# A change to a kernel

A Trainium2 kernel in raw Bass. Each change is traced through the code before it is run; then its result is given, and at the end why.

## The inputs

From the reference program:

~~~python
D_MODEL = 1024
BATCH = 1
SEQ = 256
DEPTH = 2
GRID_W = 64
MEM_LEN = 256
HEAD_DIM = 64
DA_HEADS = 4
DA_VDIM = 2 * HEAD_DIM
DA_QK = DA_HEADS * 2 * HEAD_DIM
DA_V = DA_HEADS * DA_VDIM
Q_BLOCK = 128
NA_HEADS = 8
NA_W = NA_HEADS * HEAD_DIM
NA_WIN_ROWS = 8
NA_WIN_COLS = 16
NA_QCOLS = 16
NA_KCOLS = 32
SC_W = 512
SC_K = 3
N_BRANCH = 3
BRANCH_W = 512
IN_SPLITS = (DA_QK, DA_QK, DA_V, NA_W, NA_W, NA_W, SC_W, SC_W, SC_W, N_BRANCH * D_MODEL)
IN_COLS = 7680
XA_HEADS = 4
XA_DIM = D_MODEL // XA_HEADS
D_FF = 2816
FFN_K = 3
ROPE_THETA = 10000.0
LN_EPS = 1e-5
D_MIX = D_MODEL
POOL_WIDTH = D_MIX // 4
POOL_WINDOWS = (2, 4, 8, 16)
POOL_GROUP = POOL_WIDTH // len(POOL_WINDOWS)
MOBA_WIDTH = D_MIX // 4
MOBA_HEADS = MOBA_WIDTH // HEAD_DIM
MOBA_BLOCK = 256
MOBA_TOPK = 3
MOBA_QCHUNK = 32
DIL_WIDTH = D_MIX // 4
DIL_HEADS = DIL_WIDTH // HEAD_DIM
DILATIONS = ((128, 1), (512, 4), (2048, 16))
CONV_WIDTH = D_MIX - POOL_WIDTH - MOBA_WIDTH - DIL_WIDTH
CONV_KERNEL = 31
def setup_inputs(seed=0):
    out = dict(first_inputs(seed))
    for name, value in second_inputs(seed + 1).items():
        if name != "x":
            out[name + "_2"] = value
    return out
def setup_inputs(seed=0):
    import zlib
    import numpy as np
    out = dict(_drawn_inputs(seed))
    spreads = {}
    factors = {'lam_q1': 6.622,
     'lam_q2': 4.96,
     'lam_k2': 7.276,
     'subln_g': 24.818,
     'rpb': 38.629,
     'ffn_conv_b': 8.0,
     'conv_b_2': 6.724,
     'conv_ln_b_2': 8.0}
    for name, (base, spread) in spreads.items():
        noise = np.random.default_rng([zlib.crc32(name.encode()), seed]).standard_normal(out[name].shape)
        drawn = base * np.exp(spread * noise) if base else spread * noise
        out[name] = __import__('jax').numpy.asarray(drawn.astype(out[name].dtype))
    for name, factor in factors.items():
        out[name] = (out[name] * factor).astype(out[name].dtype)
    return out
~~~

## The kernel

This version passes the check below. Parts that the changes do not touch are left out, as marked.

~~~python
import math
from contextlib import ExitStack
import numpy as np
import concourse.bass as bass
from concourse import mybir
P = 128
S = 256
D = 1024
KT = D // P
NB = KT // 2
DEPTH = 2
FF = 2816
# ... lines 13 to 20 left out
MIXER = ("cg", "ca", "qm", "km", "qd", "kd", "up", "vm", "vd")
TRI = P + S
MIXER_BANKS = {"cg": "acc0", "ca": "acc1", "qm": "acc2", "qm turned": "acc0", "km": "acc3", "km turned": "acc1",
               "qd": "acc2", "qd turned": "acc3", "kd": "acc0", "kd turned": "acc1", "up": "acc1", "vm": "acc2",
               "heads 0": "acc2", "heads 1": "acc1", "vd": "acc0", "heads 2": "out", "heads 3": "out"}
LNS = 3
# ... lines 27 to 54 left out
NC2 = 4 * 512 + 2 * TRI
class Signal:
    def __init__(self, sem, steps):
        self.sem = sem
        self.value = {k: n + 1 for n, k in enumerate(steps)}
    def at(self, key):
        return self.value[key]
class Bank:
    def __init__(self):
        self.reader = None
    def claim(self, pe, signal, key):
        if self.reader is not None:
            pe.wait_ge(self.reader[0].sem, self.reader[0].at(self.reader[1]))
        self.reader = (signal, key)
def plan():
    chunks, heads, steps = [], [], {}
    def add(kind, role, l, j=0, **more):
        chunks.append(dict(kind=kind, role=role, l=l, j=j, c=len(chunks), **more))
        return len(chunks) - 1
    def at(pos, *step):
# ... lines 75 to 80 stand in the diff
            todo.setdefault(pos, []).append(step)
        def head(kind, j, pos, last):
            h = dict(kind=kind, l=l, j=j, n=len(heads))
            heads.append(h)
            at(pos, "scores", h)
            at(pos + 1, "turn", h)
            at(pos + 2, "mix", h)
            if last:
                at(pos + 3, "back", h)
        at(base + 1, "lam", l)
        for j in range(2):
            at(add("F", "dq", l, j) + 2, "rot", chunks[-1])
            at(add("F", "dk", l, j) + 2, "rot", chunks[-1])
            add("T", "va", l, j)
        for j in range(2):
            add("F", "qb", l, j)
            add("F", "kb", l, j)
            add("T", "vb", l, j)
        for j in range(2):
            add("F", "gc", l, j)
            c = add("F", "hc", l, j)
            add("F", "gb", l, j)
            at(c + 2, "short", (l, j))
            at(c + 4, "yc", (l, j))
        for half in range(2):
            for b in range(3):
                for j in range(2):
                    add("F", "gate", l, j, half=half, b=b)
            for b in range(3):
# ... lines 110 to 130 stand in the diff
                if j == 0:
                    chunks[c]["norm"] = norm
                add("F", "fg", l, j)
            for k in {FG - 2: (), FG - 1: (FG - 3, FG - 2)}.get(j, (j - 1,)) if j else ():
                add("O", "fo", l, k)
        norm += 1
        chunks[-1]["ends"] = norm
        for j in range(4):
            head("diff", j, base + 4 + 2 * j, True)
        for j in range(8):
            head("win", j, base + 12 + j, j % 2 == 1)
        for j in range(4):
            head("xa", j, where["xq", j] + 2, True)
        order = dict(lam=-1, scores=0, rot=1, back=2, mix=3, turn=4, short=5, yc=6)
        for pos, some in todo.items():
            steps[pos] = sorted(some, key=lambda s: order[s[0]])
    norm += 1
    chunks[0]["part2"] = len(chunks)
    for l in range(DEPTH, 2 * DEPTH):
        for f in range(2):
            for j in range(FG + 1):
                if j < FG:
                    c = add("F", "sg", l, j, f=f)
                    if j == 0:
                        chunks[c]["norm"] = norm
                    add("F", "su", l, j, f=f)
# ... lines 157 to 159 left out
            chunks[-1]["ends"] = norm
            if l == DEPTH and f == 0:
                for n in range(3):
                    steps.setdefault(chunks[0]["part2"] + 3 + 2 * n, []).append(("trig", l, n))
# ... lines 164 to 166 left out
            for r, k in (("cg", "F"), ("ca", "F"), ("qm", "F"), ("km", "F"),
                         ("qd", "F"), ("kd", "F"), ("up", "T"), ("vm", "T"), ("vd", "T")):
# ... lines 169 to 173 left out
            chunks[-1]["ends"] = norm
    products = [c for c in chunks if c["kind"] != "M"]
    for n, c in enumerate(products):
        c["p"] = n
    return chunks, products, heads, steps, norm
def kernel_program(nc, xT, memT, consts, consts2, pos, par1, par2, bias, W, out):
    chunks, products, heads, steps, LAST = plan()
    END1 = 3 * DEPTH
    ctx = ExitStack()
    with ctx:
        def sb(name, shape, dt=F32, where=ctx):
            return where.enter_context(nc.sbuf_tensor(name, shape, dt))
        def sem(name):
            return ctx.enter_context(nc.semaphore(name))
        landing = ExitStack()
        raw = sb("raw", [P, RAW_RING, CH], where=landing)
        landing.close()
        wlo = sb("wlo", [P, RAW_RING, CH], F32R)
        whi = sb("whi", [P, HI_RING, CH], F32R)
        x = sb("x", [P, KT, S])
        _lead = sb("lead", [P, 48])
        xh = sb("xh", [P, KT, S], F32R)
        xl = sb("xl", [P, KT, S], F32R)
# ... lines 197 to 208 left out
        lnreg = ExitStack()
        sq = sb("sq", [P, 2, 512], where=lnreg)
        acc = sb("acc", [P, 512], where=lnreg)
        cen = sb("cen", [P, 2, 512], where=lnreg)
        lnreg.close()
        logit = sb("logit", [P, 2, 2, S])
        ew = sb("ew", [P, 4, S])
# ... lines 216 to 255 stand in the diff
        _skip4 = sb("skip_mem", [P, 24 * 256], where=oxs)
# ... lines 257 to 263 stand in the diff
        fth = sb("fth", [P, 512], where=ff)
        fp = sb("fp", [P, 512], where=ff)
# ... lines 266 to 282 stand in the diff
        yc2 = sb("yc2", [P, 2, S], where=ff)
        _lead_z = sb("lead_z", [P, 96], where=ff)
        zh = sb("zh", [P, KT, S], F32R, ff)
        zl = sb("zl", [P, KT, S], F32R, ff)
        ff.close()
# ... lines 288 to 298 left out
        poolm = cc[:, 0:2048].rearrange("p (t g s) -> p t g s", t=2, g=4)
        biasc = cc[:, 2048:2048 + 2 * TRI].rearrange("p (b s) -> p b s", b=2)
# ... lines 301 to 304 left out
        for c in chunks:
# ... lines 306 to 313 left out
            elif c["kind"] in ("F", "T"):
# ... lines 315 to 322 left out
            for name, what, *_ in steps.get(c["c"], []):
# ... lines 324 to 326 left out
                if name == "mix" and c["kind"] in ("F", "T"):
                    mix_bank[what["n"]] = (f"acc{turn % 4}", accM[:, turn % 4, :])
                    turn += 1
                elif name == "mix":
# ... lines 331 to 334 left out
        for c in chunks:
            for name, what, *more in steps.get(c["c"], []):
                key = what["n"] if isinstance(what, dict) and "n" in what else what["c"] if isinstance(what, dict) \
                    else what
                stage.setdefault(name, []).append(key)
# ... lines 340 to 344 left out
        def await_split(engine, c):
            engine.wait_ge(split_lo.sem, split_lo.at(c))
        used = sig("used", [c["c"] for c in products if "ends" not in c])
        ACT_TAKES = ("dq", "dk", "va", "qb", "kb", "vb", "gb", "gc", "gate", "xk", "xv", "xq", "fu", "fg")
# ... lines 349 to 351 left out
        def finished(c):
            return (obank, (c["ends"], NB - 1)) if "ends" in c else (used, c["c"])
        def await_chunk(engine, c):
            signal, key = finished(c)
            engine.wait_ge(signal.sem, signal.at(key))
# ... lines 357 to 363 left out
        def gain(n, k):
            if n == END1 + 1:
                return c0[:, C0["first_g"][0] + k:C0["first_g"][0] + k + 1]
            return col("norm_g", ((n - END1 - 1) % 3) * KT + k, 1, P2)
        def taker(c):
            if c["role"] in MIXER:
# ... lines 370 to 375 stand in the diff
        obank = sig("obank", [(n, b) for n in ended for b in range(NB)])
        resid = sig("resid", [(n, b) for n in ended for b in range(NB)])
        squared = sig("squared", [(n, b) for n in norms for b in range(NB)])
# ... lines 379 to 405 left out
        for c in chunks:
            for name, what, *_ in steps.get(c["c"], []):
                if (name == "scores" and what["kind"] == "diff") or (name == "mix" and what["kind"] != "diff"):
# ... lines 409 to 417 left out
        mixed = sig("mixed", stage["mix"])
        oscaled = sig("oscaled", stage["mix"])
        o2 = sig("o2", [n for n in stage["mix"] if hs[n]["kind"] == "diff"])
        omean = sig("omean", [n for n in stage["mix"] if hs[n]["kind"] == "diff"])
        oroot = sig("oroot", [n for n in stage["mix"] if hs[n]["kind"] == "diff"])
        backed = sig("backed", stage["back"])
        back_hi = sig("back_hi", stage["back"])
        back_lo = sig("back_lo", stage["back"])
# ... lines 426 to 445 left out
        mix_moved = sig("mix_moved", [(l, r) for l in L2 for r in ("up", "vm", "vd")])
# ... lines 447 to 481 left out
        by_role = {}
        for c in chunks:
            by_role.setdefault((c["role"], c["l"]), []).append(c)
        part2_from = by_role["sg", DEPTH][0]["c"]
# ... lines 486 to 506 left out
        def lead(pos):
            return pos + LEAD - 1 if pos < len(chunks) and "ends" in chunks[pos] else pos + LEAD
        def layer_of(c):
            return c["l"] % DEPTH
        def unpack(t, c):
            v = t[:, hi_slot(c) if t is whi else raw_slot(c), :]
# ... lines 513 to 516 left out
            return v.rearrange("p (k n) -> p k n", k=KT)
# ... lines 518 to 534 left out
        def _(sp):
# ... lines 536 to 539 left out
            for c in chunks:
                r = raw_slot(c)
                if c["c"] >= RAW_RING:
                    old = chunks[c["c"] - RAW_RING]
                    if old["kind"] == "M":
                        await_split(sp, old["c"])
                    else:
                        await_chunk(sp, old)
                src = memT if c["kind"] == "M" else W[c["p"]]
                sp.dma_start(raw[:, r, :], src).then_inc(landed[r], 16)
                for n in wins:
                    if c["c"] == by_role["dq", hs[n]["l"]][0]["c"] + 12 + hs[n]["j"]:
# ... lines 552 to 560 left out
        def _(pool):
# ... lines 562 to 571 left out
            def norm(n):
# ... lines 573 to 580 left out
                if n == LNS:
                    pool.wait_ge(xnew.sem, xnew.at((n, NB - 1)))
                    pool.dma_start(par[:, 0:NP1], par1[1]).then_inc(par_in, 16)
                if n == END1 - 1:
                    last = by_role["xo", DEPTH - 1][-1]
                    await_chunk(pool, last)
                    pool.dma_start(cc[:, :], consts2).then_inc(cc_in, 16)
# ... lines 588 to 595 left out
            for c in chunks:
                for name, what, *more in steps.get(c["c"], []):
                    if name == "mix" and what["kind"] == "diff":
                        pool.wait_ge(omean.sem, omean.at(what["n"]))
                        nc.gpsimd.tensor_tensor(ort, oms, mhalf, ALU.pow).then_inc(oroot.sem, 1)
                    if name == "short":
                        pool.wait_ge(short_summed.sem, short_summed.at(what))
                        pool.wait_ge(act_took.sem, act_took.at(by_role["gb", what[0]][what[1]]["c"]))
                        nc.gpsimd.tensor_tensor(cv[:, :, :], cv[:, :, :], gbv[:, :, :], ALU.mult)\
# ... lines 605 to 608 left out
                if "ends" in c:
                    norm(c["ends"])
                    if c["ends"] == END1:
                        norm(END1 + 1)
        @block.scalar
        def _(act):
            BEFORE_SPLIT = ("scores", "rot", "back", "mix", "yc", "lam")
            def split(c):
                n = c["c"]
                act.wait_ge(landed[raw_slot(c)], 16 * (n // RAW_RING + 1))
                if c["kind"] == "M":
                    act.wait_ge(used.sem, used.at(c["after"]))
# ... lines 621 to 627 left out
            def split_at(pos):
                while splits[0] <= min(pos, len(chunks) - 1):
                    splits[0] += 1
                    split(chunks[splits[0] - 1])
# ... lines 632 to 643 left out
            def norm(n, between=None, late=None):
# ... lines 645 to 649 left out
                        if b >= 1:
                            square(n, b - 1)
                    square(n, NB - 1)
                else:
# ... lines 654 to 660 stand in the diff
                if n == 0:
                    act.wait_ge(c0_in, 16)
                elif n == LAST:
                    pass
                else:
                    act.wait_ge(par_in, 16 * (1 + (n > LNS)))
                if late:
                    late()
                for b in range(NB):
                    act.wait_ge(centred.sem, centred.at((n, b)))
                    for m in range(2):
# ... lines 672 to 676 left out
                        else:
                            if n == 0:
                                g, bb = (c0[:, C0[q][0] + k:C0[q][0] + k + 1] for q in ("emb_g", "emb_b"))
                            else:
                                g, bb = (col(q, ((n - 1) % 3) * KT + k) for q in ("ln_g", "ln_b"))
                            ins = nc.scalar.activation(x[:, k, :], src, ACT.Identity, bias=bb, scale=g)
                    ins.then_inc(xnew.sem, 1)
                    if n in fed:
                        act.wait_ge(xnew.sem, xnew.at((n, b)))
                        nc.scalar.activation(xh[:, 2 * b:2 * b + 2, :], x[:, 2 * b:2 * b + 2, :], ACT.Copy)\
                            .then_inc(xhi.sem, 1)
# ... lines 688 to 694 stand in the diff
                nc.scalar.activation(dst, bank_ap, ACT.Copy).then_inc(act_took.sem, 1)
            def take(c, pos):
                r, j, l = c["role"], c["j"], c["l"]
                if "ends" in c:
                    if c["role"] == "sd" and c["f"] == 0:
# ... lines 700 to 706 stand in the diff
                src = banks_of[c["c"]] if c["kind"] not in ("O", "M") else None
                pair = src.rearrange("p (m s) -> p m s", m=2) if c["kind"] in ("F", "T") else None
                if r in ("dq", "dk"):
                    if j == 1:
                        act.wait_ge(roped.sem, roped.at(by_role[r, l][0]["c"]))
                    copy_out(rraw[:, (r == "dk") * 1, :], c, src)
                elif r in ("va", "vb"):
                    copy_out((va if r == "va" else vb)[:, :, j * S:(j + 1) * S], c, pair)
                elif r in ("qb", "kb"):
                    copy_out((qb if r == "qb" else kb)[:, 2 * j:2 * j + 2, :], c, pair)
                elif r in ("gb", "gc"):
                    if j == 1 and r == "gb":
                        act.wait_ge(yc_sum.sem, yc_sum.at((l, 0)))
                    if j == 1 and r == "gc":
                        act.wait_ge(dve_took.sem, dve_took.at(by_role["hc", l][0]["c"]))
                    copy_out((gbv if r == "gb" else gcv)[:, :, :], c, pair)
                elif r == "gate":
                    if c["half"] == 1:
                        old = [b for b in by_role["branch", l] if b["half"] == 0 and b["b"] == c["b"]][0]
                        act.wait_ge(dve_took.sem, dve_took.at(old["c"]))
                    act.wait_ge(used.sem, used.at(c["c"]))
                    nc.scalar.activation(gates[:, c["b"], 2 * j:2 * j + 2, :], pair, ACT.Tanh, scale=0.5)\
                        .then_inc(act_took.sem, 1)
                elif r == "branch" and c["b"] == 2:
                    key = (layer_of(c), c["half"])
                    act.wait_ge(merged.sem, merged.at(key))
                    nc.scalar.activation(mh[:, 4 * c["half"]:4 * c["half"] + 4, :], macc[:, :, :], ACT.Copy,
                                         scale=0.5).then_inc(merged_hi.sem, 1)
                elif r == "xk":
                    copy_out(kx[:, 2 * j:2 * j + 2, :], c, pair)
                elif r == "xv":
                    copy_out(vx[:, :, j * S:(j + 1) * S], c, pair)
                elif r == "xq":
# ... lines 740 to 742 left out
                elif r == "fg":
                    copy_out(fgp[:, j % 2, :, 1:S + 1], c, pair)
                    split_at(lead(pos))
# ... lines 746 to 749 left out
                elif r == "sg":
                    if j == 0:
                        split_at(lead(pos) - 1)
                    act.wait_ge(dve_took.sem, dve_took.at(c["c"]))
                    nc.scalar.activation(fth[:, :], fa[:, :], ACT.Tanh, scale=0.5).then_inc(f_tanh.sem, 1)
                elif r == "su":
                    if j:
                        split_at(lead(pos))
                        hidden(c)
                    else:
                        hidden(c)
                        split_at(lead(pos))
                    return True
                return False
            def hidden(c):
                j = c["j"]
                if (j >= 2):
                    down = by_role["fo" if c["role"] == "fg" else "sd", c["l"]]
# ... lines 768 to 772 left out
            def step(name, what, part=0):
                if name == "yc":
                    j = what[1]
                    act.wait_ge(yc_sum.sem, yc_sum.at(what))
                    nc.scalar.activation(yh[:, 2, 2 * j:2 * j + 2, :], cv[:, :, :], ACT.Copy)\
# ... lines 778 to 781 left out
                elif name == "scores":
                    n, kind = what["n"], what["kind"]
                    scale = 0.125 if kind == "diff" else 1.0 if kind != "xa" else 0.0625
# ... lines 785 to 787 left out
                    for i in range(4 if kind == "diff" else 2):
                        if kind == "diff":
                            src = scoreP[:, i // 2, (i % 2) * S:(i % 2 + 1) * S]
                        elif kind == "xa":
# ... lines 792 to 802 left out
                elif name == "mix" and what["kind"] == "diff":
# ... lines 804 to 810 left out
                elif name == "back":
                    n, kind, j = what["n"], what["kind"], what["j"]
                    act.wait_ge(backed.sem, backed.at(n))
                    if kind == "xa":
# ... lines 815 to 821 left out
                elif name == "trig" and part == 2:
                    act.wait_ge(angled, 1)
                    nc.scalar.activation(cs2[:, :, :], angle[:, :, :], ACT.Sin).then_inc(tabled, 1)
            def move_tokens(c):
# ... lines 826 to 829 left out
                for t in range(2):
                    dst = up[:, t, :] if r == "up" else v2[:, t, (r == "vd") * S:(r == "vd") * S + S]
# ... lines 832 to 851 left out
            def keep_pool(l):
                act.wait_ge(pool_done.sem, pool_done.at(l))
                nc.scalar.activation(pooled[:, :, :].rearrange("p a b -> p (a b)"), outP[:, :], ACT.Copy)\
# ... lines 855 to 880 left out
            def mixer(l):
# ... lines 882 to 887 left out
                split_next(m["up"])
# ... lines 889 to 895 left out
                move_tokens(m["up"])
# ... lines 897 to 924 left out
            norm(0, late=lambda: split_at(0))
            split_at(LEAD - 1)
            for c in chunks:
# ... lines 928 to 934 left out
                for name, what, *more in steps.get(pos, []):
                    if name not in BEFORE_SPLIT and not split_done:
                        split_at(lead(pos))
                        split_done = True
                    step(name, what, *more)
                if not split_done:
                    split_at(lead(pos))
            take(chunks[-1], len(chunks))
        @block.tensor
        def _(pe):
# ... lines 945 to 951 left out
            def norm_stats(n):
                outB.claim(pe, varied, n)
                if n <= END1:
                    turnB.claim(pe, ysums, n)
                    for k in range(KT):
                        if k % 2 == 0:
                            await_x(pe, n, k // 2)
                        ins = mm(turnP[:, 0:S], ones[:, :], x[:, k, :], k == 0, k == KT - 1)
                    ins.then_inc(ystats.sem, 1)
                for signal, key, src in ((summed, (n, NB - 2), accq), (squared, (n, NB - 1), sq[:, (NB - 1) % 2, :])):
                    pe.wait_ge(signal.sem, signal.at(key))
                    for h in range(2):
                        ins = mm(outP[:, 0:S], ones[:, :], src[:, h * S:(h + 1) * S], signal is summed and h == 0,
                                 signal is squared and h == 1)
# ... lines 966 to 978 left out
            def product(c, hooks, k0=0, k1=KT):
                r, kind = c["role"], c["kind"]
                if kind == "M":
                    return
                if k0 == 0:
                    await_split(pe, c["c"])
                hi, lo = unpack(whi, c), unpack(wlo, c)
                a_hi, a_lo = (mh, ml) if r == "mo" else (oh, ol) if r == "xo" else (zh, zl) if r == "wo" \
                    else (memh, meml) if r in ("xk", "xv") else (xh, xl)
# ... lines 988 to 995 stand in the diff
                    dst = banks_of[c["c"]]
                    for k in range(k0, k1):
                        for fn in hooks.get(k, []):
                            fn()
                        if c.get("norm") is not None and k % 2 == 0:
                            xlo = xlo2 if c["norm"] > END1 else xlo1 if k else xlo0
                            pe.wait_ge(xlo.sem, xlo.at((c["norm"], k // 2)))
                        for m in range(2):
                            first, last = k == 0 and m == 0, k == KT - 1
                            o = dst[:, m * S:(m + 1) * S]
                            if kind == "F":
# ... lines 1007 to 1015 left out
                    if k1 == KT:
# ... lines 1017 to 1038 left out
                else:
                    n = next(d["ends"] for d in chunks[c["c"]:] if "ends" in d)
                    group = [d for d in by_role[r, c["l"]] if d.get("f") == c.get("f")]
# ... lines 1042 to 1044 left out
                    elif r == "mo":
                        pe.wait_ge(merged_lo.sem, merged_lo.at((c["l"], j // 2)))
                    elif r == "xo":
                        h = [h["n"] for h in heads if h["kind"] == "xa" and h["l"] == c["l"] and h["j"] == j][0]
                        pe.wait_ge(back_lo.sem, back_lo.at(h))
                    elif r == "fo":
                        pe.wait_ge(f_lo.sem, f_lo.at(by_role["fg", c["l"]][j]["c"]))
                    elif r == "sd":
                        g = [d for d in by_role["su", c["l"]] if d["f"] == c["f"] and d["j"] == j][0]
# ... lines 1054 to 1060 left out
                    first, last = c is group[0], c is group[-1]
# ... lines 1062 to 1076 left out
                    if not last and k1 == KT:
                        ins.then_inc(used.sem, 1)
            def step(name, what):
# ... lines 1080 to 1085 left out
                elif name == "scores":
                    n, kind, j = what["n"], what["kind"], what["j"]
                    if kind == "diff":
                        for i in range(2):
                            scoreB[i].claim(pe, expd, n)
                        pe.wait_ge(roped.sem, roped.at(by_role["dk", what["l"]][j // 2]["c"]))
                        for i in range(4):
                            mp, t = i // 2, i % 2
                            rows = slice(64 * mp, 64 * mp + 64)
                            ins = mm(scoreP[:, mp, t * S:(t + 1) * S], qr[rows, j, t * P:(t + 1) * P],
                                     kr[rows, j, :], True)
                    elif kind == "xa":
                        scoreB[j % 2].claim(pe, expd, n)
                        for r in ("xq", "xk"):
                            c = [c for c in by_role[r, what["l"]] if c["j"] == j][0]
                            pe.wait_ge(act_took.sem, act_took.at(c["c"]))
                        for t in range(2):
                            for k in range(2):
                                ins = mm(scoreP[:, j % 2, t * S:(t + 1) * S], qx[:, j % 2, k, t * P:(t + 1) * P],
                                         kx[:, 2 * j + k, :], k == 0, k == 1)
                    else:
# ... lines 1107 to 1109 left out
                        pe.wait_ge(act_took.sem, act_took.at(by_role["kb", what["l"]][j // 4]["c"]))
# ... lines 1111 to 1127 left out
                elif name == "mix":
# ... lines 1129 to 1131 left out
                    w = {"diff": P, "xa": S}.get(kind, 64)
                    v, c = {"diff": (va, by_role.get(("va", l))), "win": (vb, by_role.get(("vb", l))),
                            "xa": (vx, by_role.get(("xv", l)))}[kind]
                    v0 = w * j
                    c = c[{"diff": j // 2, "win": j // 4, "xa": 0}[kind]]
                    if kind == "xa":
                        c = [d for d in by_role["xv", l] if d["j"] == j][0]
# ... lines 1139 to 1144 left out
                elif name == "back":
# ... lines 1146 to 1148 left out
                    for d in range(2 if kind == "xa" else 1):
# ... lines 1150 to 1159 left out
            def scores(l, i):
# ... lines 1161 to 1165 left out
                for t in range(2):
                    ins = mm(scoreP[:, i % 2, tri(t)], q2[rows, (kind == "d") * 1, j // 2, t * P:(t + 1) * P],
                             k2[rows, (kind == "d") * 1, j // 2, keys(t)], True)
# ... lines 1169 to 1177 left out
            def weigh(l, i):
# ... lines 1179 to 1186 left out
                mm(o[:, 0:S], v2[:, 0, v0:v0 + 64], e[:, 0:S], True, False)
                mm(o[:, P:S], v2[:, 1, v0:v0 + 64], e[:, S:TRI], False, True).then_inc(mix_weighed.sem, 1)
            def pool(l):
                outB.claim(pe, pool_kept, l)
                pe.wait_ge(mix_moved.sem, mix_moved.at((l, "up")))
                pe.wait_ge(cc_in, 16)
                for g in range(4):
                    for t in range(2):
                        ins = mm(outP[64 * (g % 2):64 * (g % 2) + 64, (g // 2) * S:(g // 2 + 1) * S],
                                 up[:, t, 64 * g:64 * g + 64], poolm[:, t, g, :], t == 0, t == 1)
                ins.then_inc(pool_done.sem, 1)
            def pool_weights(l):
# ... lines 1199 to 1201 left out
                for g in range(4):
                    rows = slice(64 * (g % 2), 64 * (g % 2) + 64)
                    ins = mm(outP[rows, (g // 2) * S:(g // 2 + 1) * S], pw[rows, g // 2, :],
                             pooled[rows, g // 2, :], True)
# ... lines 1206 to 1221 left out
            def mixer(l):
# ... lines 1223 to 1246 left out
                product(m["up"], {}, 0, 1)
                scores(l, 3)
                product(m["up"], {}, 1, 8)
# ... lines 1250 to 1291 left out
            PE_STEPS = ("rot", "back", "mix", "turn", "scores")
            SPREAD = 8
            pe.wait_ge(set_up, 2)
            def needs(c, name, what):
                return c["role"] == "xo" and name == "back" and what["j"] == c["j"]
# ... lines 1297 to 1302 left out
            for c in chunks:
                pos = c["c"]
                if c["role"] in MIXER + ("wo",):
                    if c["role"] == "cg":
                        mixer(c["l"])
                    if "ends" in c:
                        hook(pos + 1, 7, lambda n=c["ends"]: norm_stats(n))
                        hook(pos + 2, 4, lambda n=c["ends"]: norm_spread(n))
                    continue
                mine = [s for s in steps.get(pos, []) if s[0] in PE_STEPS]
                needed = [i + 1 for i, (name, what, *_) in enumerate(mine) if c["kind"] == "M" or needs(c, name, what)]
# ... lines 1314 to 1317 left out
                    else:
                        hook(pos, SPREAD * (i - first) // (len(mine) - first),
                             lambda name=name, what=what: step(name, what))
                product(c, hooks.get(pos, {}))
# ... lines 1322 to 1328 stand in the diff
                    norm_stats(n)
                    norm_spread(n)
                    if n == END1:
                        hook(pos + 1, 7, lambda n=n + 1: norm_stats(n))
# ... lines 1333 to 1337 left out
        def _(dve):
# ... lines 1339 to 1345 left out
            BEFORE_SPLIT = ("scores", "rot", "back", "mix", "turn", "yc", "lam")
            def split(c):
                n = c["c"]
                dve.wait_ge(split_hi.sem, split_hi.at(n))
                if c["kind"] == "M":
# ... lines 1351 to 1357 left out
            def split_at(pos):
                while splits[0] <= min(pos, len(chunks) - 1):
                    splits[0] += 1
                    split(chunks[splits[0] - 1])
# ... lines 1362 to 1400 left out
            def norm_var(n):
                rms = n > END1
                if n == 0:
                    dve.wait_ge(c0_in, 16)
                if not rms:
# ... lines 1406 to 1408 left out
                tiny_stats(1.0 / D, not rms, sums, msq, var, LN_EPS if not rms else RMS_EPS, varied.sem)
            def norm_diag(n):
                rms = n > END1
                dve.wait_ge(rooted.sem, rooted.at(n))
                diagonals(1.0 / D, sums, root, mroot, diaged.sem, None if rms else mdiaged.sem)
# ... lines 1414 to 1420 stand in the diff
                if between and rms:
                    between()
                if rms and n != LAST:
# ... lines 1424 to 1431 left out
                def scale(b):
                    if b >= 2:
                        dve.wait_ge(xnew.sem, xnew.at((n, b - 2)))
                    v.tensor_tensor(c3(b), bank_of_x(b), ra, ALU.mult).then_inc((centred if rms else scaled).sem, 1)
# ... lines 1436 to 1442 left out
                for b in range(NB):
                    if b >= 2:
                        scale(b)
                    if rms:
# ... lines 1447 to 1450 left out
                    if n in fed and b == 2:
                        dve.wait_ge(xhi.sem, xhi.at((n, 0)))
                        v.tensor_tensor(xl[:, 0:2, :], x[:, 0:2, :], xh[:, 0:2, :].bitcast(F32), ALU.subtract)\
# ... lines 1454 to 1460 stand in the diff
                link(v.tensor_tensor(own, rows.rearrange("p (g s) -> p g s", s=P),
                                     ident.unsqueeze(1).broadcast_to([P, 2, P]), ALU.mult))
                return v.tensor_reduce(dst, own, AX, ALU.add)
# ... lines 1464 to 1471 left out
            def diagonals(inv, sums, root_, mroot_, done, mdone):
# ... lines 1473 to 1475 left out
                if mdone is None:
# ... lines 1477 to 1481 left out
            def take(c, pos):
                r, j, l = c["role"], c["j"], c["l"]
                if "ends" in c:
                    if c["role"] == "sd" and c["f"] == 0:
# ... lines 1486 to 1492 stand in the diff
                src = banks_of[c["c"]] if c["kind"] not in ("O", "M") else None
                pair = src.rearrange("p (m s) -> p m s", m=2) if c["kind"] in ("F", "T") else None
                if r in DVE_TAKES:
                    dve.wait_ge(used.sem, used.at(c["c"]))
                if r == "hc":
                    if j == 0:
                        for e in (0, S + 1):
                            link(v.memset(pc[:, :, e:e + 1], 0.0))
                    dve.wait_ge(act_took.sem, act_took.at(by_role["gc", l][j]["c"]))
                    v.tensor_tensor(pc[:, :, 1:S + 1], gcv[:, :, :], pair, ALU.mult).then_inc(dve_took.sem, 1)
                elif r == "branch":
                    half, b = c["half"], c["b"]
                    dst = macc if b == 0 else mtmp
                    if b == 0:
                        last = [g for g in by_role["gate", l] if g["half"] == half][-1]
# ... lines 1508 to 1510 left out
                    v.scalar_tensor_tensor(dst[:, :, :].rearrange("p a b -> p (a b)"),
                                           gates[:, b, :, :].rearrange("p a b -> p (a b)"), 1.0, src,
                                           ALU.add, ALU.mult).then_inc(dve_took.sem, 1)
                    if b:
                        dve.wait_ge(dve_took.sem, dve_took.at(c["c"]))
                        ins = v.tensor_tensor(macc[:, :, :], macc[:, :, :], mtmp[:, :, :], ALU.add)
# ... lines 1517 to 1524 left out
                elif r == "fg":
# ... lines 1526 to 1537 left out
                    split_at(lead(pos))
# ... lines 1539 to 1543 left out
                elif r == "sg":
                    if c.get("norm") is not None:
# ... lines 1546 to 1550 left out
                    split_at(lead(pos) - (j == 0))
# ... lines 1552 to 1554 left out
                elif r == "su":
# ... lines 1556 to 1560 left out
                    if j:
                        split_at(lead(pos))
                        hidden_lo(c)
                    else:
                        hidden_lo(c)
                        split_at(lead(pos))
# ... lines 1567 to 1572 left out
            def scale_tables():
                dve.wait_ge(tabled, 1)
                link(v.tensor_tensor(csr[:, :, :], cs2[:, :, :], rstdb[:, :].unsqueeze(1).broadcast_to([P, 2, S]),
                                     ALU.mult))
            def turned_to(c):
                if c["role"] in ("dq", "dk"):
                    return (kr if c["role"] == "dk" else qr)[:, 2 * c["j"]:2 * c["j"] + 2, :]
                return (k2 if c["role"][0] == "k" else q2)[:, (c["role"][1] == "d") * 1, :, :]
# ... lines 1581 to 1609 left out
            def root_scaled(c):
                r = c["role"]
                dve.wait_ge(used.sem, used.at(c["c"]))
                cos, sin = (csr[:, i, :].unsqueeze(1).broadcast_to([P, 2, S]) for i in range(2))
# ... lines 1614 to 1677 left out
            def mixer(l):
# ... lines 1679 to 1692 left out
                split_next(m["up"])
# ... lines 1694 to 1779 left out
            def step(name, what, part=0):
                if name == "short":
                    j = what[1]
                    hc = by_role["hc", what[0]][j]["c"]
                    dve.wait_ge(dve_took.sem, dve_took.at(hc))
                    for i in range(3):
                        for m in range(2):
                            w = col("sc_w", 4 * i + 2 * j + m)
                            src = pc[:, m, i:i + S]
                            if i == 0:
                                ins = v.tensor_scalar(cv[:, m, :], src, w, None, ALU.mult)
                            else:
                                ins = v.scalar_tensor_tensor(cv[:, m, :], src, w, cv[:, m, :], ALU.mult, ALU.add)
# ... lines 1793 to 1795 left out
                elif name == "yc":
                    j = what[1]
                    dve.wait_ge(yc_hi.sem, yc_hi.at(what))
                    v.tensor_tensor(yl[:, 2, 2 * j:2 * j + 2, :], cv[:, :, :],
# ... lines 1800 to 1856 left out
                elif name == "mix":
# ... lines 1858 to 1863 left out
                    else:
                        dve.wait_ge(mixed.sem, mixed.at(n))
                        w, at = (S, 0) if kind == "xa" else (64, 64 * (j % 2))
# ... lines 1867 to 1941 left out
    at = {"dq": 0, "dk": 512, "va": 1024, "qb": 1536, "kb": 2048, "vb": 2560, "gb": 3072, "gc": 3584, "hc": 4096}
# ... lines 1943 to 1970 left out
def layout(i):
    _, products, _, _, _ = plan()
    out = {}
    for name, key in (("xT", "x"), ("memT", "mem")):
# ... lines 1975 to 1997 left out
    back = t[:, None] - t[None, :]
# ... lines 1999 to 2045 left out
~~~

## The check

Each version is built for the chip and then run in the instruction-level simulator with its race detector on. The run must end, and the outputs must be finite and agree with the reference within bounds. A version can fail by a data race, a semaphore race, a deadlock, NaN or inf, wrong values, a read of memory that it has not written, or a refusal by the build. The simulator fills memory that was never written with NaN and refuses most reads of bytes that still belong to an earlier tile.

## Change 1, to the kernel above

~~~diff
--- before.py
+++ after.py
@@ -75,6 +75,9 @@
         steps.setdefault(pos, []).append(step)
     norm = 0
     for l in range(DEPTH):
+        if l:
+            for r, j in (("xk", 1), ("xv", 1)):
+                add("T" if r == "xv" else "F", r, l, j, mem=mem)
         base = len(chunks)
         todo = {}
         def at(pos, *step):
@@ -110,21 +113,26 @@
                 add("B", "branch", l, 0, half=half, b=b)
         for j in range(3):
             add("O", "mo", l, j)
-        add("M", "mem", l)
+        mem = add("M", "mem", l)
         chunks[-1]["after"] = [c["c"] for c in chunks if c["role"] == "branch"][-1]
         add("O", "mo", l, 3)
         chunks[base]["norm"] = norm
         norm += 1
         chunks[-1]["ends"] = norm
         where = {}
-        for r, j in (("xk", 0), ("xv", 0), ("xk", 1), ("xv", 1), ("xq", 0), ("xk", 2), ("xq", 1), ("xk", 3),
-                     ("xq", 2), ("xq", 3), ("xv", 2), ("xv", 3)):
-            where[r, j] = add("T" if r == "xv" else "F", r, l, j)
+        order = (("xk", 0), ("xv", 0), ("xk", 1), ("xv", 1), ("xq", 0), ("xk", 2), ("xq", 1), ("xk", 3),
+                 ("xq", 2), ("xq", 3), ("xv", 2), ("xv", 3)) if l == 0 else \
+            (("xk", 2), ("xv", 2), ("xk", 3), ("xv", 3), ("xq", 0), ("xq", 1), ("xq", 2), ("xq", 3))
+        for r, j in order:
+            where[r, j] = add("T" if r == "xv" else "F", r, l, j, mem=mem)
         chunks[where["xq", 0]]["norm"] = norm
         for j in range(4):
             add("O", "xo", l, j)
         norm += 1
         chunks[-1]["ends"] = norm
+        if l == 0:
+            for r, j in (("xk", 0), ("xv", 0)):
+                add("T" if r == "xv" else "F", r, 1, j, mem=mem)
         for j in range(FG + 1):
             if j < FG:
                 c = add("F", "fu", l, j)
@@ -216,40 +224,42 @@
         wd = sb("wd", [P, 2, S])
         eT = sb("eT", [P, 2, 2, S])
         otok = sb("otok", [P, 2, S])
+        kvs = ExitStack()
+        kx = sb("kx", [P, KT, S], where=kvs)
+        vx = sb("vx", [P, 2, D], where=kvs)
         part1 = ExitStack()
         yh = sb("yh", [P, 3, 4, S], F32R, part1)
         yl = sb("yl", [P, 3, 4, S], F32R, part1)
         att = ExitStack()
         biasr = sb("biasr", [P, 3, 2, S], where=att)
-        qr = sb("qr", [P, 4, S], where=att)
-        kr = sb("kr", [P, 4, S], where=att)
         qb = sb("qb", [P, 4, S], where=att)
         kb = sb("kb", [P, 4, S], where=att)
-        va = sb("va", [P, 2, 512], where=att)
         vb = sb("vb", [P, 2, 512], where=att)
+        gbv = sb("gbv", [P, 2, S], where=att)
+        rotary = ExitStack()
+        qr = sb("qr", [P, 4, S], where=rotary)
+        kr = sb("kr", [P, 4, S], where=rotary)
+        va = sb("va", [P, 2, 512], where=rotary)
+        rotary.close()
+        gates = sb("gates", [P, 3, 4, S], where=att)
+        sct = ExitStack()
+        mtmp = sb("mtmp", [P, 4, S], where=sct)
+        sct.close()
+        gcv = sb("gcv", [P, 2, S], where=att)
+        pc = sb("pc", [P, 2, S + 2], where=att)
+        cv = sb("cv", [P, 2, S], where=att)
         att.close()
         mrg = ExitStack()
         mh = sb("mh", [P, KT, S], F32R, mrg)
         ml = sb("ml", [P, KT, S], F32R, mrg)
         macc = sb("macc", [P, 4, S], where=mrg)
         mrg.close()
-        hold = ExitStack()
-        _skip = sb("skip_att", [P, 30 * 256], where=hold)
-        gates = sb("gates", [P, 3, 4, S], where=hold)
-        gbv = sb("gbv", [P, 2, S], where=hold)
-        gcv = sb("gcv", [P, 2, S], where=hold)
-        pc = sb("pc", [P, 2, S + 2], where=hold)
-        cv = sb("cv", [P, 2, S], where=hold)
-        mtmp = sb("mtmp", [P, 4, S], where=hold)
-        hold.close()
         part1.close()
         xat = ExitStack()
         memh = sb("memh", [P, KT, S], F32R, xat)
         meml = sb("meml", [P, KT, S], F32R, xat)
         _skip2 = sb("skip_y", [P, 8 * 256], where=xat)
         _skip3 = sb("skip_m", [P, 20 * 256], where=xat)
-        kx = sb("kx", [P, KT, S], where=xat)
-        vx = sb("vx", [P, 2, D], where=xat)
         qx = sb("qx", [P, 2, 2, S], where=xat)
         xat.close()
         oxs = ExitStack()
@@ -257,7 +267,18 @@
         oh = sb("oh", [P, KT, S], F32R, oxs)
         ol = sb("ol", [P, KT, S], F32R, oxs)
         oxs.close()
+        kvs.close()
         ff = ExitStack()
+        cc = sb("cc", [P, NC2], where=ff)
+        cs2 = sb("cs2", [P, 2, S], where=ff)
+        angle = sb("angle", [P, 2, S], where=ff)
+        csr = angle
+        _trail_c = sb("trail_c", [P, 256], where=ff)
+        q2 = sb("q2", [P, 2, 2, S], where=ff)
+        k2 = sb("k2", [P, 2, 2, S], where=ff)
+        v2 = sb("v2", [P, 2, 512], where=ff)
+        up = sb("up", [P, 2, S], where=ff)
+        pooled = sb("pooled", [P, 2, S], where=ff)
         fu = sb("fu", [P, 2, 512], where=ff)
         fgp = sb("fgp", [P, 2, 2, S + 2], where=ff)
         fa = sb("fa", [P, 512], where=ff)
@@ -266,17 +287,8 @@
         _lead_f = sb("lead_f", [P, 120], where=ff)
         fh = sb("fh", [P, 2, 2, S], F32R, ff)
         fl = sb("fl", [P, 2, 2, S], F32R, ff)
-        cc = sb("cc", [P, NC2], where=ff)
-        cs2 = sb("cs2", [P, 2, S], where=ff)
-        angle = sb("angle", [P, 2, S], where=ff)
-        csr = angle
         posf = sb("posf", [P, S], where=ff)
         posi = sb("posi", [P, S], mybir.dt.int32, ff)
-        q2 = sb("q2", [P, 2, 2, S], where=ff)
-        k2 = sb("k2", [P, 2, 2, S], where=ff)
-        v2 = sb("v2", [P, 2, 512], where=ff)
-        up = sb("up", [P, 2, S], where=ff)
-        pooled = sb("pooled", [P, 2, S], where=ff)
         hpad = sb("hpad", [P, 2, S + TAPS - 1], where=ff)
         sgm = sb("sgm", [P, 512], where=ff)
         yc = sb("yc", [P, 2, S], where=ff)
@@ -370,6 +382,8 @@
                 return (mix_moved if c["kind"] == "T" else mix_took), (c["l"], c["role"])
             return (act_took if c["role"] in ACT_TAKES else dve_took), c["c"]
         norms = list(range(LAST + 1))
+        covered = [c["ends"] for c in chunks if "ends" in c and c is not chunks[-1]
+                   and chunks[c["c"] + 1]["role"] == "xk"]
         ended = [n for n in norms if n not in (0, END1 + 1)]
         lns = [n for n in norms if n <= END1]
         fed = [n for n in norms if n not in (END1, LAST)]
@@ -654,7 +668,7 @@
                     for b in range(NB):
                         await_x(act, n, b)
                         square(n, b)
-                if between and (n > END1 or n % LNS == 1):
+                if between and (n > END1 or n in covered):
                     between()
                 if END1 < n < LAST:
                     return
@@ -688,7 +702,7 @@
                     elif n == END1:
                         act.wait_ge(xnew.sem, xnew.at((n, b)))
                         upper(n + 1, b)
-                if between and n <= END1 and n % LNS != 1:
+                if between and n <= END1 and n not in covered:
                     between()
             def copy_out(dst, c, bank_ap):
                 act.wait_ge(used.sem, used.at(c["c"]))
@@ -700,7 +714,7 @@
                         norm(c["ends"])
                         return True
                     norm(c["ends"], lambda: split_at(pos + 2),
-                         (lambda: split_at(pos + 3)) if c["role"] == "mo" else None)
+                         (lambda: split_at(pos + 3)) if c["ends"] in covered else None)
                     if c["ends"] == END1:
                         norm(END1 + 1)
                     return True
@@ -988,8 +1002,7 @@
                 if r in ("fo", "sd"):
                     a_hi, a_lo = fh[:, c["j"] % 2, :, :], fl[:, c["j"] % 2, :, :]
                 if r in ("xk", "xv"):
-                    mem = by_role["mem", c["l"]][0]["c"]
-                    await_split(pe, mem)
+                    await_split(pe, c["mem"])
                 if kind in ("F", "T"):
                     for name in claims[c["c"]] if k0 == 0 else []:
                         bank[name].claim(pe, *taker(c))
@@ -1322,7 +1335,7 @@
                 n = c.get("ends")
                 if n is None or c["role"] == "sd" and c["f"] == 0:
                     continue
-                if c["role"] == "mo":
+                if n in covered:
                     hook(pos + 1, 5, lambda n=n: norm_stats(n))
                     hook(pos + 2, 1, lambda n=n: norm_spread(n))
                 elif n <= END1 or n == LAST:
@@ -1414,7 +1427,7 @@
             def norm(n, between=None, late=None):
                 rms = n > END1
                 norm_front(n)
-                if between and not rms and n % LNS == 1:
+                if between and not rms and n in covered:
                     between()
                 norm_var(n)
                 norm_diag(n)
@@ -1454,7 +1467,7 @@
                             .then_inc(xlo0.sem, 1)
                 if n == END1:
                     lo_part(n + 1, NB - 1)
-                if between and n <= END1 and n % LNS != 1:
+                if between and n <= END1 and n not in covered:
                     between()
             def own_tokens(rows, dst, q):
                 own = diag[:, :, q, :]
@@ -1486,7 +1499,7 @@
                         norm_front(c["ends"])
                         return True
                     norm(c["ends"], lambda: split_at(pos + 2),
-                         (lambda: split_at(pos + 3)) if c["role"] == "mo" else None)
+                         (lambda: split_at(pos + 3)) if c["ends"] in covered else None)
                     if c["ends"] == END1:
                         norm(END1 + 1)
                     return True
~~~

### Trace

1. Hunks in order.
- `plan`, start of a layer: layer 1 begins with chunks `xk` 1 and `xv` 1, tied to the earlier `mem`, ahead of `base`.
- `plan`, body: `mem` keeps the M chunk's index. Layer 0 keeps its twelve-chunk order. Layer 1 uses eight chunks: xk2, xv2, xk3, xv3, xq0 to xq3. Layer 1's `xk` 0 and `xv` 0 follow layer 0's `xo`.
- SBUF: `kx` and `vx` move to a new `kvs` stack; the rotary buffers share bytes with `gates`, and `mtmp` with `gcv`/`pc`/`cv`; `cc`, `cs2`, `angle` and the mixer tensors move to the front of `ff`, with a new `trail_c`.
- `covered`: norms whose ending chunk is followed by an `xk`. It replaces the `n % LNS == 1` and `role == "mo"` tests in ACT, DVE and PE.
- PE `product`: waits for `c["mem"]` instead of the layer's own mem.

2. Names in `plan`. At l = 0 the early block is skipped, and `mem` is assigned before the first use of `mem=mem`. At l = 1 the early block uses layer 0's M chunk; the later adds use layer 1's. The tuple `order` is consumed by its loop, and `order = dict(lam=-1, ...)` replaces it before `sorted` runs. Nothing fails here.

3. SBUF map, in KiB per partition from the start of `kvs`. `kx` 0-8, `vx` 8-16, `yh` 16-28, `yl` 28-40, `biasr` 40-46, `qb` 46-50, `kb` 50-54, `vb` 54-58, `gbv` 58-60, `qr`/`kr`/`va` 60-72 shared with `gates`, `mtmp` 72-76 over `gcv` and `pc`. Then `mh` 40-48, `ml` 48-56, `macc` 56-60; `memh` 16-24, `meml` 24-32, `qx` 60-64; `oh` 40-48, `ol` 48-56. In `ff`: `cc` 0-11, `cs2` 11-13, `angle` 13-15, `trail_c` 15-16, the mixer tensors 16-32, `fu` 32-36, `fgp` 36 to about 40, `fa` to `fp` up to about 46, `fh`/`fl` 46.5-54.5. The end of `ff` grows by `trail_c`, 1 KiB. The whole total cannot be formed, since allocations are left out.

4. Do layer 0's `memh` and `meml` last until layer 1's early products read them? Layer 0's feed-forward writes only `fu` and later, from 32 up; `memh` and `meml` end at 32. `yh` of layer 1 is written by steps at `base` or later, behind PE work that follows `xk` 1 and `xv` 1. They survive.

5. Does layer 1's `xk` 0 overwrite `kx[:, 0:2, :]` while layer 0 reads it? Number layer 0's chunks from xk0 = 0: xq0 4, xq1 6, xq2 8, xq3 9, xv2 10, xv3 11, xo0 to xo3 12 to 15. Head 3 has scores at 11 and mix at 13; layer 1's `xk` 0 is chunk 16. `copy_out` waits for `used` of that product, and MATMULs complete in program order by the Trainium skill's TensorE page. The reads are ahead of the write.

6. `cc` at 0-11 lies over `kx` and part of `vx`. Its DMA follows `await_chunk(pool, last)` with `last = by_role["xo", DEPTH - 1][-1]`, a product behind the last reads of `kx` and `vx` on PE. That line closes it.

7. `gates` over `qr`, `kr`, `va`: the last diff head has scores at base+10 and mix at base+12; the first gate chunk is base+18, and ACT waits for its `used`. Ordered. `mtmp` over `pc`: the second short step is at base+18, and the first branch is base+24, on the same DVE stream. The order of issue is right; whatever further link the DVE needs sits partly in left-out lines, so no more is claimed.

8. Which norms are `covered`? The ends of layer 0's `mo` (next xk0), `xo` (next layer 1's xk0), `fo` (next xk1), and layer 1's `mo` (next xk2). Each is followed by at least two products that do not need the norm, so the hooks at `pos + 1` and `pos + 2` have products to run in. The next chunk with a `norm` comes after those two.

9. Now the attention heads against layer 1's shorter list. The head call is unchanged: `head("xa", j, where["xq", j] + 2, True)`, which puts scores at pos, turn at pos+1, mix at pos+2 and `at(pos + 3, "back", h)`. So back stands five chunks after its xq. Do all backs still come ahead of the `xo` that wants them?

In layer 0, the backs are at 9, 11, 13, 14 and xo0 to xo3 at 12, 13, 14, 15. Each back precedes its `xo`.

In layer 1, number from xk2 = 0: xv2 1, xk3 2, xv3 3, xq0 4, xq1 5, xq2 6, xq3 7, xo0 8, xo1 9, xo2 10, xo3 11. Head 0: scores 6, turn 7, mix 8, back 9. Head 1: back 10. Head 2: back 11. Head 3: back 12. Each back is one chunk after its `xo`.

10. Does PE need the back before xo0? In `product`, for `r == "xo"`: `h = [... h["j"] == j][0]` and `pe.wait_ge(back_lo.sem, back_lo.at(h))`. At chunk 8 PE waits for head 0's `back_lo`. "back" is in `PE_STEPS`, and PE takes `mine` from `steps.get(pos, [])` for the chunk it is at, so head 0's back is issued at chunk 9, behind this wait on the same queue.

11. Could something else satisfy the wait? ACT's back step starts with `act.wait_ge(backed.sem, backed.at(n))`, and `back_hi` and `back_lo` follow in the same chain. The PE lines that increment `backed` are left out, but the back step itself stands in PE's `step` and in `PE_STEPS`. `back_lo.at(h)` is the count of head 0 in stage order; earlier heads give at most one less, and later backs are also issued after chunk 8.

Could the rescue `needs` move it? `needs` tests `name == "back" and what["j"] == c["j"]` only over `mine`, the steps of the same pos. At chunk 8 these are scores of head 2, turn of head 1 and mix of head 0; no back is among them. Hooks are passed as `hooks.get(pos, {})`, keyed by position, so chunk 9's cannot run inside chunk 8.

12. Follow it on: PE stands at xo0 of layer 1; ACT and DVE stop for the scores of head 2, which PE issues inside xo0, behind this wait; the weight DMAs stop when the ring fills. Nothing can raise `back_lo`.

13. Weighing. The PE wait in step 10 is certain on every schedule, met in layer 1's cross attention. Remaining risks are the 1 KiB of `ff` against a total that cannot be formed, and unseen DVE ordering; neither shows a fault on the printed lines. The riskiest reuse, `memh` kept across the feed-forward, is closed by `fu` starting at 32 KiB. The forecast is that the run stops in a deadlock at layer 1's first `xo`.

Verdict before the run: it deadlocks (chance of passing: 4 in 100).

### Result

The version deadlocked.

~~~text
DeadlockException: Deadlock detected!
simulate(): machine quiescent with 25 timeline(s) still parked — deadlock:
  core 0 I-11172: parked on SemWait { wait: SyncWait { sync_type: semaphore, id: 159, ant_name: Some("back_lo"), wait_mode: sem_ge_imm, wait_value: Some(21), wait_reg: None }, receive_overhead_ns: 12 }
  core 0 I-1994: parked on SemWait { wait: SyncWait { sync_type: semaphore, id: 146, ant_name: Some("maxed"), wait_mode: sem_ge_imm, wait_value: Some(31), wait_reg: None }, receive_overhead_ns: 8 }
  core 0 I-22855: parked on SemWait { wait: SyncWait { sync_type: semaphore, id: 144, ant_name: Some("scored"), wait_mode: sem_ge_imm, wait_value: Some(31), wait_reg: None }, receive_overhead_ns: 7 }
[cut]
~~~

## Trying a fix

Steps 9 and 10 found this. PE's `back_lo` wait for 21 is layer 1's head 0: 12 backs in layer 0, 8 of `diff` and `win`, then this one. The waits for `scored` and `maxed` at 31 are head 2's, likely stopped behind it. The `xq` chunks must come earlier.

~~~diff
--- before.py
+++ after.py
@@ -123,5 +123,5 @@
         order = (("xk", 0), ("xv", 0), ("xk", 1), ("xv", 1), ("xq", 0), ("xk", 2), ("xq", 1), ("xk", 3),
                  ("xq", 2), ("xq", 3), ("xv", 2), ("xv", 3)) if l == 0 else \
-            (("xk", 2), ("xv", 2), ("xk", 3), ("xv", 3), ("xq", 0), ("xq", 1), ("xq", 2), ("xq", 3))
+            (("xk", 2), ("xv", 2), ("xq", 0), ("xq", 1), ("xq", 2), ("xq", 3), ("xk", 3), ("xv", 3))
         for r, j in order:
             where[r, j] = add("T" if r == "xv" else "F", r, l, j, mem=mem)
~~~

With xk2 as 0, `xq` stands at 2 to 5 and the backs at 7 to 10, one chunk ahead of `xo` at 8 to 11. Head 3 has scores at 7, after xk3 at 6, and mix at 9, after xv3 at 7. Two chunks still cover the norm, as after layer 0's `fo`. The new SBUF overlaps and the left-out waits, which the deadlock may have hidden, are the main risk. Chance of passing: 72 in 100.

The patched version passed the check.

The run confirms that the new order ends the deadlock and agrees with the reference; the patched version was not run on a chip. It cures the fault: each back is issued one chunk before its `xo`. It gives up part of the cover, two chunks under layer 1's norm before `xq` 0 instead of four. The offset in the `head("xa", ...)` call is another place to mend, untried here, so "must come earlier" says more than was shown.

## Why change 1 failed

The rule that decides is in the code's loop: PE issues in program order, and a wait at its head holds every later step, the one that would satisfy it included. Before the change both layers had the twelve-chunk order, with backs at 9, 11, 13 and 14 before `xo` at 12 to 15. The Trainium skill's page on hangs lists unsatisfiable semaphore waits as a cause of kernel hangs, so a chip would stall too (not run).

The trace in hindsight. The forecast was right, by the real cause; steps 9 and 10 decided it. Step 1 is false in listing "`mtmp` with `gcv`/`pc`/`cv`": `mtmp` covers 72 to 76 KiB, `gcv` 72 to 74, `pc` 74 to 76 and 16 bytes, so `cv` starts past its end; step 3 names only `gcv` and `pc`. Step 11 rested on left-out PE lines, as it says. The build went through, which settles step 13's doubt about the space of `ff`. As to the DVE ordering raised in step 7, the patched version passed with the race detector on, which found no fault there.

To carry over. When a change shortens or reorders a chunk list that other steps are placed against by fixed offsets, recompute each step's position against the chunk that waits for it, on the engine that issues both.
